# A change to a kernel

A Trainium2 kernel in raw Bass. Each change is traced through the code before it is run; then its result is given, and at the end why.

## The inputs

From the reference program:

~~~python
D_MODEL = 1024
BATCH = 1
SEQ = 512
DEPTH = 2
DEC_BATCH = 1
DEC_SEQ = 256
PAST_LEN = 128
GRID_W = 64
HEAD_DIM = 64
ROPE_THETA = 10000.0
NORM_EPS = 1e-6
Q_BLOCK = 128
A_Q_HEADS = 4
A_KV_HEADS = 2
CONV_CH = 256
CONV_WIDTH = 31
C_Q_HEADS = 4
C_KV_HEADS = 2
WINDOW = 128
GLA_HEADS = 4
GLA_DK = 64
GLA_DV = 64
GLA_RANK = 16
GLA_TAU = 16.0
GLA_CHUNK = 64
N_BRANCH = 4
BRANCH_W = 256
N_EXPERTS = 16
EXPERT_FF = 1024
EC_CAPACITY = 2
PLE_DIM = 256
A_COLS = (A_Q_HEADS + 2 * A_KV_HEADS) * HEAD_DIM
B_COLS = 2 * CONV_CH
C_COLS = (C_Q_HEADS + 2 * C_KV_HEADS) * HEAD_DIM
D_COLS = GLA_HEADS * (2 * GLA_DK + 2 * GLA_DV) + 2 * GLA_RANK
G_COLS = N_BRANCH * D_MODEL
IN_COLS = A_COLS + B_COLS + C_COLS + D_COLS + G_COLS
kernel_name = 'hybrid_parallel_encoder_ec_moe'
F32 = jnp.float32
~~~

The reference program's inputs, by name, type and shape:

~~~text
x_prompt: float32 [1, 512, 1024]
x_sample: float32 [1, 256, 1024]
p_prompt: float32 [2, 1, 512, 256]
p_sample: float32 [2, 1, 256, 256]
norm_mix: float32 [2, 1024]
w_in: float32 [2, 1024, 6688]
qk_norm: float32 [2, 2, 64]
sink_logit: float32 [2, 4]
conv_dw: float32 [2, 31, 256]
conv_dw_b: float32 [2, 256]
conv_ln_g: float32 [2, 256]
conv_ln_b: float32 [2, 256]
gla_w2: float32 [2, 2, 16, 256]
gla_b2: float32 [2, 2, 256]
gla_norm: float32 [2, 64]
w_branch: float32 [2, 4, 256, 1024]
w_out: float32 [2, 1024, 1024]
norm_ffn: float32 [2, 1024]
w_router: float32 [2, 1024, 16]
w_gate_e: float32 [2, 16, 1024, 1024]
w_up_e: float32 [2, 16, 1024, 1024]
w_down_e: float32 [2, 16, 1024, 1024]
norm_ple: float32 [2, 1024]
w_ple_gate: float32 [2, 1024, 1024]
w_ple_proj: float32 [2, 256, 1024]
norm_final: float32 [1024]
~~~

## The kernel

This version passes the check below. Parts that the changes do not touch are left out, as marked.

~~~python
from contextlib import ExitStack
import concourse.bass as bass
from concourse import mybir
import numpy as np
F32 = mybir.dt.float32
F32R = mybir.dt.float32r
I32 = mybir.dt.int32
U32 = mybir.dt.uint32
ALU = mybir.AluOpType
ACT = mybir.ActivationFunctionType
AX = mybir.AxisListType
DEPTH, D, SEQ, DEC = 2, 1024, 512, 256
TOK = SEQ + DEC
NT = TOK // 128
GROUPS = [(0, SEQ // 128), (SEQ // 128, NT)]
TILE_GROUP = [GROUPS[0]] * (SEQ // 128) + [GROUPS[1]] * (DEC // 128)
KT = D // 128
HD = 64
EPS = 1e-6
UC = 2592
IN_COLS = UC + 4 * D
NCH = 6
CW = UC // NCH
NB = 4
NE, CAPP, CAPS = 16, 2 * SEQ // 16, 2 * DEC // 16
CAP = CAPP + CAPS
# ... lines 27 to 32 left out
QA, KA, VA, UB, UG, QC, KC, VC, QD, KD, VD, RD, ZL = (
    0, 256, 384, 512, 768, 1024, 1280, 1408, 1536, 1792, 2048, 2304, 2560)
ES = 24
S_W, S_G, S_O, S_E = 0, 4 * NCH, 4 * NCH + 8, 4 * NCH + 16
S_P = S_E + ES * NE
SPL = S_P + 16
R_W, R_G, R_O, R_E, R_P = 0, 3, 4, 5, 5 + 16
# ... lines 40 to 48 stand in the diff
TPL = T_N2 + 12
C_O, C_P, CPL = 6, 8, 12
AA_P, AAPL = 36, 48
AD_P, ADPL = 12, 24
K_ID = 0
# ... lines 54 to 60 left out
def shape_constants():
# ... lines 62 to 92 left out
    sp = np.concatenate([-ts, ts], 1)
# ... lines 94 to 96 left out
def build(nc, x_p, x_s, p_p, p_s, norm_mix, w_in, qk_norm, sink, conv_w, conv_b, ln_g, ln_b, gla_w2, gla_b2,
# ... lines 98 to 100 left out
    with ctx:
# ... lines 102 to 106 left out
        g_d = nc.dram_tensor("gate_logits", [NF, 128, TOK], F32).ap()
        h2_d = nc.dram_tensor("h2_rows", [TOK, D], F32).ap()
        cst = sb("cst", [128, K_N])
        ident = cst[:, K_ID:K_ID + 128]
# ... lines 111 to 117 left out
        w2b = sb("w2b", [33, 512])
# ... lines 119 to 127 left out
        rqk = sb("rqk", [128, NT, 6])
        bns = sb("bns", [128, NT, 6])
        bnv = sb("bnv", [128, NT, 2])
        oss = sb("oss", [128, NT, 4])
        eps1, eps64 = sb("eps1", [128, 1]), sb("eps64", [128, 1])
# ... lines 133 to 143 left out
        raw = [at(f"raw{i}", [128, 1024], R0 + i * 4096) for i in range(RAW)]
# ... lines 145 to 158 left out
        ublk = u[:, :, 0:2048].rearrange("p t (b h n) -> p t b h n", h=2, n=256)
        urblk = ur[:, :, 0:2048].rearrange("p t (b h n) -> p t b h n", h=2, n=256)
        gates0 = at("gates0", [128, NB, NT, 128], M0 + 4 * 8192)
        gates = (gates0, u[:, :, 2048:2560].rearrange("p t (i n) -> p i t n", n=128))
# ... lines 163 to 192 left out
        def mix(name, shape, dt=F32):
            n = 4
            for v in shape[1:]:
                n *= v
            off = m_at[0]
            m_at[0] = (off + n + 31) // 32 * 32
            assert m_at[0] <= M0 + MIX, name
            return at(name, shape, off, dt)
# ... lines 201 to 208 left out
        s1 = mix("s1", [128, 384])
        s2 = mix("s2", [128, 384])
        s3 = mix("s3", [128, 384])
# ... lines 212 to 220 left out
        rA = mix("rA", [128, 2, 6, 2, HD])
# ... lines 222 to 236 left out
        def qk_bank(kind):
            b = 2 * (kind == "C")
            return (PS[:, b, :].rearrange("p (h n) -> p h n", n=128),
                    PS[:, b + 1, 0:256].rearrange("p (g n) -> p g n", n=128))
        m_at[0] = M0
        la = mix("la", [128, NT, 512])
        kvs = mix("kvs", [128, 2 * NT, 4, HD])
        E3 = mix("E3", [128, 3, 512])
        TT = mix("TT", [128, 3, 512])
        att = mix("att", [128, 2, 512])
        dec = mix("dec", [128, NT, 8])
        zlT = mix("zlT", [33, 128])
        osq = mix("osq", [128, 256])
        PS = ctx.enter_context(nc.psum_tensor("PS", [128, 8, 512], F32))
        s_cst = sem("s_cst")
        s_raw = [sem(f"s_raw{i}") for i in range(ES)]
        s_hi = sem("s_hi")
        s_lo = sem("s_lo")
# ... lines 255 to 261 left out
        s_ssq, s_rqk = sem("s_ssq"), sem("s_rqk")
        s_bn, s_bnr = sem("s_bn"), sem("s_bnr")
        s_oss, s_or = sem("s_oss"), sem("s_or")
        s_xn = sem("s_xn")
        s_tp = sem("s_tp")
        s_thi = sem("s_thi")
        s_tlo = sem("s_tlo")
        s_acc = sem("s_acc")
        s_ea = sem("s_ea")
# ... lines 271 to 286 left out
        s_zs = sem("s_zs")
        s_zr = sem("s_zr")
# ... lines 289 to 295 left out
        s_g = [sem(f"s_g{i}") for i in range(11)]
        s_scan = sem("s_scan")
        s_h = [sem(f"s_h{i}") for i in range(10)]
        s_od = sem("s_od")
        s_fraw = [sem(f"s_fraw{i}") for i in range(FRAW)]
        s_fhi = sem("s_fhi")
        s_flo = sem("s_flo")
        s_fused = sem("s_fused")
        s_fev = sem("s_fev")
        s_fout = [sem(f"s_fout{i}") for i in range(2)]
        s_gl = [[sem(f"s_gl{n}_{i}") for i in range(NB)] for n in range(2)]
# ... lines 307 to 309 left out
        s_ga1, s_ga2 = sem("s_ga1"), sem("s_ga2")
        s_mg = sem("s_mg")
# ... lines 312 to 330 left out
        w_br_f = w_branch.rearrange("l b k n -> (l b k) n")
# ... lines 332 to 338 left out
        def cols(tile, nk, n):
            return tile[:, 0:nk * n].rearrange("p (k n) -> p k n", n=n)
# ... lines 341 to 346 stand in the diff
            return (s_ptA, l * 24 + m + 1) if m < 24 else (s_ptC, l * 24 + m - 24 + 1)
        def wait_alone(eng, sem_, value):
            value = eng.to_reg(value)
            eng.wait_ge(s_cst, 16)
            eng.wait_ge(sem_, value)
# ... lines 352 to 357 left out
        def _(sp):
            sp.dma_start(cst[:], consts).then_inc(s_cst, 16)
# ... lines 360 to 363 left out
            def load(step, j, src, r0, nk, c0, n):
                sp.wait_ge(s_lo, step + 1)
                fetch(j % RAW, src, r0, nk, c0, n)
            for t in range(2):
                sp.wait_ge(s_xin[t], 16)
            for l in range(DEPTH):
# ... lines 370 to 373 left out
                def load_gate(f):
                    if f < FRAW:
                        sp.wait_ge(s_lo, l * SPL + (S_G + RAW))
                    else:
                        sp.wait_ge(s_flo, l * NF + (f - FRAW + 1))
# ... lines 379 to 409 stand in the diff
                def expert(e, s):
                    if s < 16:
                        fetch(s, (wg_f, wu_f)[s // 4 % 2], l * (NE * D) + e * D + s % 4 * 256, 2, s // 8 * 512, 512)
# ... lines 413 to 415 left out
                for s in range(ES):
                    if s < RAW:
                        sp.wait_ge(s_lo, l * SPL + (S_E + s + 1))
                    elif s < RAW + 12:
                        sp.wait_ge(s_rt, l + 1)
                    expert(0, s)
                with sp.Fori(0, NE - 1) as e:
                    for s in range(ES):
                        sp.wait_ge(s_lo, l * SPL + e * ES + (S_E + s + 1 + RAW))
# ... lines 425 to 570 left out
        def _(act):
# ... lines 572 to 580 left out
            def hi(step, j, w, rounds):
                hi_part(step, j % RAW, w, l * LAND + ((rounds + j // RAW) * 16 + 16))
            def gate_hi(l, f):
                act.wait_ge(s_fraw[f % FRAW], l * (16 * len(range(f % FRAW, NF, FRAW))) + (f // FRAW * 16 + 16))
                act.wait_ge(s_fused, l * NF + f + 1)
                A(fhi[f % FSPLIT][:], raw[f % FRAW][:].rearrange("p (k n) -> p k n", n=128), ACT.Copy).then_inc(s_fhi, 1)
            def gate_out(l, f):
                act.wait_ge(s_fused, l * NF + (f + 1 + FSPLIT))
                if f >= 2:
                    act.wait_ge(s_fout[f % 2], l * (8 * NF) + f // 2 * 16)
                b = gate_bank(f)
                A(fout[f % 2], PS[:, b:b + 2, :].rearrange("p a n -> p (a n)")[:, 0:TOK], ACT.Copy).then_inc(s_fev, 1)
# ... lines 593 to 599 left out
            def t_hi(j, dst, src):
                act.wait_ge(s_tp, j + 1)
                A(dst, src, ACT.Copy).then_inc(s_thi, 1)
# ... lines 603 to 613 left out
            for l in range(DEPTH):
                norm(l, 0, T_N0, hT[0])
                def u_out(ck, t):
                    accumulated(act, l * CPL + ck, l * SPL + ck * 4 + 3, t)
                    A(u[:, t, bass.ds(ck * CW, CW)], PS[:, t, 0:CW], ACT.Copy).then_inc(s_ea, 1)
# ... lines 619 to 621 left out
                def w_chunk(ck, j, ahead):
                    for n in range(3 if ahead else 0):
                        hi_w(ck, j, 4 + n)
                    for t in range(NT):
                        u_out(ck, t)
                    if ahead:
# ... lines 628 to 647 stand in the diff
                            act.wait_ge(s_zr, l * NT + t + 1)
                        q, k = qk_bank(kind)
# ... lines 650 to 665 left out
                for n in range(49):
# ... lines 667 to 677 left out
                    if n >= 1 and unit(n - 1)[0] == "C":
# ... lines 679 to 683 left out
                        if h == 3:
                            act.wait_ge(s_sk, l * NT + t + 1)
                            A(es[:, 4 * t:4 * t + 4], sk[:, 4 * t:4 * t + 4], ACT.Exp).then_inc(s_es, 1)
                gate_hi(l, F_CONV + 1)
                act.wait_ge(s_bn, l + 1)
                A(bnv[:, :, 1], bnv[:, :, 1], ACT.Sqrt, bias=eps1[:]).then_inc(s_bnr, 1)
                for t in range(NT):
                    act.wait_ge(s_zn, l * NT + t + 1)
                    A(u[:, t, UB:UB + 256], zn[:, t % 2, :], ACT.Silu).then_inc(s_ob, 1)
                    if t == 1:
                        gate_out(l, F_CONV)
                        gate_hi(l, F_GLA)
# ... lines 696 to 701 stand in the diff
                    old = (TT if n % 2 == 0 else E3)
                    if n < NT:
                        act.wait_ge(s_g[0], l * NT + n + 1)
                        A(zlT[0:32, :], PS[0:32, 0, 0:128], ACT.Copy).then_inc(s_g[1], 1)
# ... lines 706 to 712 stand in the diff
                        A(buf[:, 0, :], PS[:, 1, :], ACT.Abs)
                        act.drain()
                        A(buf[:, 0, :], buf[:, 0, :], ACT.Exp, scale=-1.0)
                        act.drain()
# ... lines 717 to 722 stand in the diff
                for t in range(NT):
                    act.wait_ge(s_h[0], l * NT + t + 1)
                    A(E3[:, 0, :], PS[:, 0, :], ACT.Exp)
# ... lines 726 to 748 stand in the diff
                            act.wait_ge(s_gl[g % 2][i], l * 64 + (g // 2 * 16 + 16))
                            A(gates[g % 2][:, i], gates[g % 2][:, i], ACT.Sigmoid).then_inc(s_sg, 1)
                    if g >= 1:
                        hi(l * SPL + (S_G + g + 3), g + 3, 1024, R_G)
                        act.wait_ge(s_mg, l * 8 + g)
# ... lines 754 to 813 left out
        def _(dve):
# ... lines 815 to 818 left out
            def lo(step, j, w, slots=RAW):
                dve.wait_ge(s_hi, step + 1)
                V.tensor_tensor(wlo[j % SPLIT][:, 0:w], raw[j % slots][:, 0:w], whi[j % SPLIT][:, 0:w].bitcast(F32),
                                ALU.subtract).then_inc(s_lo, 1)
            def gate_lo(l, f):
                dve.wait_ge(s_fhi, l * NF + f + 1)
                V.tensor_tensor(flo[f % FSPLIT][:], raw[f % FRAW][:].rearrange("p (k n) -> p k n", n=128),
                                fhi[f % FSPLIT][:].bitcast(F32), ALU.subtract).then_inc(s_flo, 1)
            def t_lo(j, dst, src, hi_part):
                dve.wait_ge(s_thi, j + 1 + 2)
                V.tensor_tensor(dst, src, hi_part.bitcast(F32), ALU.subtract).then_inc(s_tlo, 1)
            def tbank(j, n=4, w=128):
                return PS[:, 6 + j % 2, 0:n * w].rearrange("p (k n) -> p k n", n=w)
            def normalise(l3, sq, st, t):
# ... lines 833 to 838 left out
                V.scalar_tensor_tensor(rows[:, t, :], rows[:, t, :], rs[:, t:t + 1], gain[:], ALU.mult,
                                       ALU.mult).then_inc(s_xn, 1)
# ... lines 841 to 850 left out
            def bc(ap, n):
                return ap.unsqueeze(2).broadcast_to([128, ap.shape[1], n])
            def heads(ap):
                return ap.rearrange("p (h d) -> p h d", d=HD)
# ... lines 855 to 877 stand in the diff
                    for pair in range(2):
                        qp = q_pair(kind, pair, t)[64:128]
                        V.tensor_tensor(qp, q[64:128, 2 * pair:2 * pair + 2, :], qp.bitcast(F32), ALU.subtract)
                    kl = k_lo(kind)[:, :, t * 128:(t + 1) * 128]
                    for g in range(2):
# ... lines 883 to 891 stand in the diff
                    sn_ = cst[:, K_RA + 256 + pt * HD:K_RA + 256 + (pt + 1) * HD]
                    x = u[:, t, QA:QA + 384]
                    V.tensor_tensor(heads(s2[:]), heads(x), bc(rqk[:, t, :], HD), ALU.mult)
# ... lines 895 to 898 left out
                    for hf in range(2):
                        o, i_ = 16 * hf, 16 * (1 - hf)
                        V.tensor_tensor(s3[:].rearrange("p (h a d) -> p h a d", a=2, d=32)[:, :, :, o:o + 16],
                                        s2[:].rearrange("p (h a d) -> p h a d", a=2, d=32)[:, :, :, i_:i_ + 16],
                                        sn_.rearrange("p (a d) -> p a d", d=32)[:, :, o:o + 16].unsqueeze(1)
                                        .broadcast_to([128, 6, 2, 16]), ALU.mult)
                    dve.drain()
                    if t >= 2:
# ... lines 907 to 913 stand in the diff
                qk_lo("A", NT - 1)
                qk_lo("C", NT - 1)
# ... lines 916 to 919 left out
                def tap(n):
                    k, c = n // 2, n % 2
                    z = zT[:, c, k:k + AW]
                    if k == 0:
                        V.tensor_scalar(zacc[:, c, :], z, cw[:, c, 0:1], cb[:, c:c + 1], ALU.mult,
                                        ALU.add).then_inc(s_conv, 1)
# ... lines 926 to 986 left out
                for t in range(NT):
# ... lines 988 to 992 left out
                    V.tensor_tensor(zn[:, t % 2, :], zn[:, t % 2, :], lng[:], ALU.mult)
                    dve.drain()
# ... lines 995 to 1000 stand in the diff
                    buf = (E3 if n % 2 == 0 else TT)
                    old = (TT if n % 2 == 0 else E3)
                    if n >= 1:
                        m = n - 1
                        dve.wait_ge(s_g[6], l * NT + m + 1)
                        V.tensor_tensor(old[:, 1, :].rearrange("p (a n) -> p a n", a=2),
                                        u[:, m, KD:KD + 256].unsqueeze(1).broadcast_to([128, 2, 256]),
                                        old[:, 1, :].rearrange("p (a n) -> p a n", a=2), ALU.mult).then_inc(s_g[7], 1)
                    if n < NT:
                        dve.wait_ge(s_g[3], l * NT + n + 1)
                        V.scalar_tensor_tensor(la[:, n, :], PS[:, 1, :], 0.0, buf[:, 0, :], ALU.min,
                                               ALU.subtract).then_inc(s_g[4], 1)
                        gate_lo(l, F_GLA + n + 1)
                    if n >= 1:
                        dve.wait_ge(s_g[8], l * NT + m + 1)
                        for c in range(2):
# ... lines 1017 to 1022 stand in the diff
                        if r >= c1_ - c0:
# ... lines 1024 to 1035 left out
                for n in range(NT + 1):
                    m = n - 1
                    if n >= 1:
                        wait_alone(dve, s_h[6], l * NT + m + 1)
# ... lines 1040 to 1045 stand in the diff
                            e = E3[:, k, :].rearrange("p (a n) -> p a n", a=2)
# ... lines 1047 to 1054 stand in the diff
                        for par in range(2):
                            V.tensor_copy(ob[:, :, par, :], PS[:, (5, 2)[par], 0:128].rearrange("p (a d) -> p a d", d=HD))
                        dve.drain().then_inc(s_h[9], 1)
                    if n < NT:
                        dve.wait_ge(s_h[3], l * NT + n + 1)
                        V.tensor_copy(TT[:, 2, :], PS[:, 4, :]).then_inc(s_h[5], 1)
                    if n >= 1:
# ... lines 1062 to 1087 stand in the diff
                        for i in range(NB):
                            dve.wait_ge(s_sg, l * 32 + 4 * g + i + 1)
                            if i < NB - 1:
                                dve.wait_ge(s_br[i], l * 8 + g + 1)
                            else:
                                dve.wait_ge(s_used, l * SPL + (S_G + g + 1 + SPLIT))
                            G = gates[g % 2][:, i]
                            V.tensor_tensor(G, G, PS[:, 2 * i:2 * i + 2, :].rearrange("p a n -> p (a n)")[:, 0:TOK]
                                            .rearrange("p (t n) -> p t n", n=128), ALU.mult).then_inc(s_gm[i], 1)
# ... lines 1097 to 1190 left out
        def _(pe):
# ... lines 1192 to 1194 left out
            def transposes(j, b, blocks, free, np_=128, w=128):
                sm_, v = free
                pe.wait_ge(sm_, v)
                for n, x in enumerate(blocks):
                    m = nc.tensor.transpose(PS[:, 6 + b, n * np_:(n + 1) * np_], x, ident[0:np_, 0:np_])
                m.then_inc(s_tp, 1)
# ... lines 1201 to 1238 left out
            def gate_step(l, f, k0=0, k1=KT):
                if k0 == 0:
                    pe.wait_ge(s_flo, l * NF + f + 1)
                    pe.wait_ge(s_fev, l * NF + f + 1)
                for k in range(k0, k1):
                    m = transposed(gate_bank(f), [w[f % FSPLIT][:, k, :] for w in (fhi, flo)],
                                   [lambda a, b, x=x: x[:, k, a * 128:b * 128] for x in hT], k == 0, k == KT - 1)
                if k1 == KT:
                    m.then_inc(s_fused, 1)
# ... lines 1248 to 1251 left out
            for l in range(DEPTH):
                norm(l, 0, T_N0)
                wait_alone(pe, s_tlo, l * TLL + lo_count(T_N0 + 11) + 2)
                with pe.Fori(0, NCH // 2) as i:
                    for j in range(2):
                        chunk(l * SPL + i * 8 + 4 * j, CW, lambda t: (s_ea, l * AAPL + i * 12 + (j * 6 + t + 1)))
                gate_step(l, F_ROPE)
# ... lines 1259 to 1265 stand in the diff
                        if t >= 1:
                            pe.wait_ge(low, l * NT + t)
# ... lines 1268 to 1274 left out
                for t in range(NT):
                    if t in (2, 4):
                        gate_step(l, F_Z + t // 2 - 1)
                    pe.wait_ge(s_zr, l * NT + t + 1)
# ... lines 1279 to 1285 left out
                for n in range(50):
# ... lines 1287 to 1298 left out
                    if 1 <= n <= 48:
# ... lines 1300 to 1304 left out
                        for k in range(nk):
                            mm = nc.tensor.transpose(PS[:, 2 + m % 2, k * 128:(k + 1) * 128],
                                                     P[:, m % 2, k * 128:(k + 1) * 128], ident)
                        mm.then_inc(s_pt, 1)
                    if n >= 2:
# ... lines 1310 to 1315 left out
                        for k in range(nk):
                            mm = nc.tensor.matmul(PS[:, 4 + (m // 4) % 2, h * HD:(h + 1) * HD],
                                                  PT[:, m % 2, k * 128:(k + 1) * 128], u[:, k0 + k, v0:v0 + HD],
                                                  start=k == 0, stop=k == nk - 1)
                        mm.then_inc(s_pv, 1)
                pe.wait_ge(s_conv, l * (2 * CONVW) + 2 * CONVW)
                pe.wait_ge(s_o, l * 12 + 12)
                for t in range(NT):
                    a0 = t * 128 + (PAD if t >= 4 else 0)
                    for c in range(2):
                        m = nc.tensor.transpose(PS[:, t, c * 128:(c + 1) * 128], zacc[:, c, a0:a0 + 128], ident)
# ... lines 1327 to 1332 stand in the diff
                    m = n - 1
                    if n < NT:
# ... lines 1335 to 1354 stand in the diff
                            pe.wait_ge(s_g[9], l * NT + n - 1)
                        old = (TT if n % 2 == 0 else E3)
                        for c in range(2):
                            cr = slice(64 * c, 64 * c + 64)
                            for d in range(2):
                                for h in range(4):
                                    mm = nc.tensor.matmul(
                                        PS[64 * (h % 2):64 * (h % 2) + 64, 4 + c, (2 * d + h // 2) * HD:(2 * d + h // 2 + 1) * HD],
                                        old[cr, 1, d * 256 + h * HD:d * 256 + (h + 1) * HD],
                                        u[cr, m, VD + h * HD:VD + (h + 1) * HD], start=True, stop=True)
                        mm.then_inc(s_g[8], 1)
                gate_step(l, F_SCAN)
                pe.wait_ge(s_scan, l + 1)
                for n in range(NT + 1):
                    m = n - 1
                    if n < NT:
                        if n >= 1:
                            pe.wait_ge(s_h[1], l * NT + n)
                        if n >= 2:
                            pe.wait_ge(s_h[7], l * NT + n - 1)
                        for b, k in ((0, 1), (1, 0)):
                            for d in range(2):
                                mm = nc.tensor.matmul(PS[:, b, d * 256:(d + 1) * 256], cum[3 * d + k],
                                                      la[:, n, d * 256:(d + 1) * 256], start=True, stop=True)
                        mm.then_inc(s_h[0], 1)
                        gate_step(l, F_GLB + n, 0, KT // 2)
                    if n >= 1:
                        pe.wait_ge(s_h[4], l * NT + n)
                        pe.wait_ge(s_h[5], l * NT + n)
                        if n < NT:
                            pe.wait_ge(s_h[1], l * NT + n + 1)
                        for par in range(2):
                            g = slice(64 * par, 64 * par + 64)
                            for k in range(4):
                                mm = nc.tensor.matmul(PS[:, par, k * 128:(k + 1) * 128],
                                                      TT[g, 1, k * 128:(k + 1) * 128], TT[g, 0, k * 128:(k + 1) * 128],
                                                      start=True, stop=True)
# ... lines 1392 to 1397 stand in the diff
                            pe.wait_ge(s_h[9], l * NT + n - 1)
                        ga, gb = TILE_GROUP[m]
                        for par in range(2):
                            g = slice(64 * par, 64 * par + 64)
                            for p in range(2):
                                h = 2 * p + par
                                ob = PS[:, (5, 2)[par], p * HD:(p + 1) * HD]
                                for d in range(2):
                                    k = 2 * d + p
                                    mm = nc.tensor.matmul(ob, att[:, par, k * 128:(k + 1) * 128],
                                                          u[:, m, VD + h * HD:VD + (h + 1) * HD],
                                                          start=d == 0, stop=False, skip_group_check=True)
                                for d in range(2):
                                    k = 2 * d + p
                                    for c in range(2):
# ... lines 1413 to 1415 left out
                                        mm = nc.tensor.matmul(
# ... lines 1417 to 1420 left out
                        mm.then_inc(s_h[8], 1)
                    if n < NT:
                        pe.wait_ge(s_h[2], l * NT + n + 1)
                        if n >= 1:
                            pe.wait_ge(s_h[9], l * NT + n)
                        for b in range(3):
                            for k in range(4):
# ... lines 1428 to 1447 stand in the diff
                                           [lambda a, b, h=h: urblk[:, a:b, i, h, c] for h in (1, 0)], k == 0, k == 1)
                        m.then_inc(s_br[i] if i < NB - 1 else s_used, 1)
# ... lines 1450 to 1454 left out
                def router(t):
                    pe.wait_ge(s_thi, l * TPL + (T_N1 + 2 * t + 2 + 2))
                    for k in range(KT):
                        mm = nc.tensor.matmul(PS[:, 2, t * NE:(t + 1) * NE], hTf[:, k, t * 128:(t + 1) * 128],
# ... lines 1459 to 1461 left out
                for t in range(NT - 2, NT):
                    mm = router(t)
                mm.then_inc(s_rt, 1)
                pe.wait_ge(s_af, l + 1)
                for t in range(NT):
                    b, o = (3, t) if t < 4 else (4, t - 4)
                    mm = nc.tensor.transpose(PS[0:NE, b, o * 128:(o + 1) * 128], lg[:, t, :], ident)
                mm.then_inc(s_aft, 1)
                wait_alone(pe, s_pick, l + 1)
                for n in range(2):
                    mm = nc.tensor.transpose(PS[0:CAP, 5, n * NE:(n + 1) * NE], pick[:, n, :], ident[0:NE, 0:NE])
# ... lines 1473 to 1518 left out
    kind, t, h = ("A", "C")[n // 24], n % 24 // 4, n % 4
# ... lines 1520 to 1538 left out
        args.append(nc.dram_tensor(name, a.shape, mybir.dt.from_np(a.dtype), kind="ExternalInput").ap())
# ... lines 1540 to 1544 left out
~~~

## The check

Each version is built for the chip and then run in the instruction-level simulator with its race detector on. The run must end, and the outputs must be finite and agree with the reference within bounds. A version can fail by a data race, a semaphore race, a deadlock, NaN or inf, wrong values, a read of memory that it has not written, or a refusal by the build. The simulator fills memory that was never written with NaN and refuses most reads of bytes that still belong to an earlier tile.

## Change 1, to the kernel above

~~~diff
--- before.py
+++ after.py
@@ -40,9 +40,11 @@
 LAND = (R_P + 2) * 16
 RAW, SPLIT = 8, 4
 NF, FRAW, FSPLIT = NB * D // 128, 3, 2
-F_ROPE, F_Z, F_ATT, F_CONV, F_GLA, F_SCAN, F_GLB = 0, 6, 8, 17, 19, 25, 26
+F_ROPE, F_Z, F_ATT, F_CONV, F_GLA, F_SCAN, F_GLB, F_TAIL = 0, 5, 7, 16, 18, 24, 25, 31
 F_UNITS = [n for n in range(44) if n >= 16 or n % 2 == 0]
 T_N0, T_G, T_N1 = 0, 12, 24
+T_UNITS = [("AB", 0), ("AB", 1), ("C", 0), ("AB", 2), ("AB", 3), ("C", 1), ("AB", 4), ("AB", 5), ("C", 2),
+           ("D", 0), ("D", 1), ("D", 2)]
 T_E = T_N1 + 12
 T_P = T_E + 4 * NE + 2
 T_N2 = T_P + 6
@@ -341,6 +343,22 @@
         def lo_count(j):
             return j + 1 if j < T_N1 else j + 1 - 12
         TLL = TPL - 12
+        def branch_units(n):
+            return [k for k, (kind, m) in enumerate(T_UNITS)
+                    if (kind == "AB" and m == n) or (kind == "C" and 2 * m + 1 == n)]
+        def branch_bank(k):
+            kind, m = T_UNITS[k]
+            return PS[:, (4, 3, 5)[m] if kind == "D" else 3, :].rearrange("p (k n) -> p k n", n=256)
+        def branch_src(k, h):
+            kind, m = T_UNITS[k]
+            if kind == "AB":
+                return [ublk[:, m, b, 0, h * 128:(h + 1) * 128] for b in (0, 1)]
+            return [ublk[:, t, 2 if kind == "C" else 3, 0, h * 128:(h + 1) * 128] for t in (2 * m, 2 * m + 1)]
+        def branch_dst(k, part):
+            kind, m = T_UNITS[k]
+            if kind == "AB":
+                return urblk[:, m, 0:2, part, :]
+            return urblk[:, 2 * m:2 * m + 2, 2 if kind == "C" else 3, part, :]
         def gate_bank(f):
             return 6
         def pt_done(l, m):
@@ -379,31 +397,42 @@
                     sp.dma_start(raw[f % FRAW][:].rearrange("p (k n) -> p k n", n=128),
                                  w_in_f[bass.ds(l * D, D), UC + f % NB * D + f // NB * 128:UC + f % NB * D + f // NB * 128 + 128]
                                  .rearrange("(k p) n -> p k n", p=128)).then_inc(s_fraw[f % FRAW], 16)
+                def load_branch(g):
+                    sp.wait_ge(s_lo, l * SPL + (S_G + g + 1))
+                    sp.dma_start(raw[g][:].rearrange("p (k n) -> p k n", n=128),
+                                 w_br_f[bass.ds(l * (NB * 256), NB * 256), g * 128:(g + 1) * 128]
+                                 .rearrange("(k p) n -> p k n", p=128)).then_inc(s_raw[g], 16)
+                def load_gates(g):
+                    for i in range(NB):
+                        if g >= 2:
+                            sp.wait_ge((s_mg, s_ga1, s_ga2, s_mg)[i], l * 8 + (g - 1))
+                        sp.dma_start(gates[g % 2][:, i], g_d[g * NB + i].rearrange("p (t n) -> p t n", n=128)
+                                     ).then_inc(s_gl[g % 2][i], 16)
                 for f in range(FRAW):
                     load_gate(f)
                 for f in range(NF):
                     if f + FRAW < NF:
                         load_gate(f + FRAW)
+                    if f == NF - 1:
+                        sp.wait_ge(s_flo, l * NF + NF)
+                        for g in range(FRAW):
+                            load_branch(g)
+                        sp.wait_ge(s_fout[0], l * (8 * NF) + 8 * NF)
+                        sp.wait_ge(s_fout[1], l * (8 * NF) + 8 * NF - 16)
+                        sp.wait_ge(s_h[8], l * NT + NT)
+                        load_gates(0)
                     sp.wait_ge(s_fev, l * NF + f + 2)
                     sp.dma_start(g_d[f], fout[f % 2]).then_inc(s_fout[f % 2], 16)
-                wait_alone(sp, s_flo, l * NF + NF)
-                wait_alone(sp, s_fused, l * NF + NF + FSPLIT)
+                sp.wait_ge(s_fused, l * NF + NF + FSPLIT)
+                sp.wait_ge(s_od, 2 * l + 2)
+                load_gates(1)
                 for n in range(2):
-                    wait_alone(sp, s_fout[n], l * (8 * NF) + 8 * NF)
-                for g in range(8):
-                    sp.wait_ge(s_lo, l * SPL + (S_G + g + 1))
-                    sp.dma_start(raw[g][:].rearrange("p (k n) -> p k n", n=128),
-                                 w_br_f[bass.ds(l * (NB * 256), NB * 256), g * 128:(g + 1) * 128]
-                                 .rearrange("(k p) n -> p k n", p=128)).then_inc(s_raw[g], 16)
-                for g in range(10):
+                    sp.wait_ge(s_fout[n], l * (8 * NF) + 8 * NF)
+                for g in range(FRAW, 8):
+                    load_branch(g)
+                for g in range(2, 10):
                     if g < 8:
-                        for i in range(NB):
-                            if g < 2:
-                                sp.wait_ge(s_od, l + 1)
-                            else:
-                                sp.wait_ge((s_mg, s_ga1, s_ga2, s_mg)[i], l * 8 + (g - 1))
-                            sp.dma_start(gates[g % 2][:, i], g_d[g * NB + i].rearrange("p (t n) -> p t n", n=128)
-                                         ).then_inc(s_gl[g % 2][i], 16)
+                        load_gates(g)
                     if g >= 2:
                         j = g - 2
                         load(l * SPL + (S_O + j), j, w_out_f, l * D + (j % 4) * 256, 2, (j // 4) * 512, 512)
@@ -628,20 +657,22 @@
                         hi_w(ck, j, 7)
                 for n in range(4):
                     hi(l * SPL + n, n, 2 * CW, R_W)
-                with act.Fori(0, 2) as i:
-                    for j in range(2):
-                        w_chunk(i * 2 + j, 4 * j, True)
-                w_chunk(4, 0, True)
+                for ck in range(5):
+                    w_chunk(ck, 4 * (ck % 2), True)
+                    if ck == 1:
+                        act.wait_ge(s_ssq, l + 1)
+                        A(rqk[:], rqk[:], ACT.Sqrt, bias=eps64[:]).then_inc(s_rqk, 1)
+                    if ck == 2:
+                        act.drain()
+                        for t in range(NT):
+                            A(u[:, t, UG:UG + 256], u[:, t, UG:UG + 256], ACT.Sigmoid).then_inc(s_zs, 1)
                 act.wait_ge(s_lo, l * SPL + (S_G + RAW))
                 gate_hi(l, 0)
                 w_chunk(5, 4, False)
                 for t in range(NT):
-                    A(u[:, t, UG:UG + 256], u[:, t, UG:UG + 256], ACT.Sigmoid).then_inc(s_zs, 1)
-                act.wait_ge(s_ssq, l + 1)
-                A(rqk[:], rqk[:], ACT.Sqrt, bias=eps64[:]).then_inc(s_rqk, 1)
-                for t in range(NT):
-                    gate_hi(l, t + 1)
-                    gate_out(l, t)
+                    if t < NT - 1:
+                        gate_hi(l, t + 1)
+                        gate_out(l, t)
                     for kind, landed, done in (("A", s_tA, s_qA), ("C", s_tC, s_qC)):
                         act.wait_ge(landed, l * NT + t + 1)
                         if kind == "C":
@@ -696,6 +727,8 @@
                 gate_out(l, F_CONV + 1)
                 A(u[:, :, RD:RD + 256], u[:, :, RD:RD + 256], ACT.Silu)
                 act.drain().then_inc(s_g[10], 1)
+                def branch_hi(k):
+                    t_hi(l * TPL + (T_G + k), branch_dst(k, 1), branch_bank(k))
                 act.wait_ge(s_az, l + 1)
                 for n in range(NT + 1):
                     buf = (E3 if n % 2 == 0 else TT)
@@ -706,7 +739,7 @@
                     if n >= 1:
                         act.wait_ge(s_g[5], l * NT + n)
                         A(old[:, 1, :], PS[:, 2, :], ACT.Exp)
-                        A(dec[:, n - 1, :], PS[:, 3, 0:8], ACT.Exp)
+                        A(dec[:, n - 1, :], PS[:, 0, 128:136], ACT.Exp)
                         act.drain().then_inc(s_g[6], 1)
                     if n < NT:
                         act.wait_ge(s_g[2], l * NT + n + 1)
@@ -717,6 +750,8 @@
                         A(buf[:, 0, :], buf[:, 0, :], ACT.Ln, bias=1.0).then_inc(s_g[3], 1)
                         gate_hi(l, F_GLA + n + 1)
                         gate_out(l, F_GLA + n)
+                        for k in branch_units(n):
+                            branch_hi(k)
                 gate_hi(l, F_GLB)
                 gate_out(l, F_SCAN)
                 act.wait_ge(s_scan, l + 1)
@@ -726,23 +761,25 @@
                     A(E3[:, 1, :], PS[:, 0, :], ACT.Exp, scale=-1.0)
                     A(E3[:, 2, :], PS[:, 1, :], ACT.Exp)
                     act.drain().then_inc(s_h[1], 1)
-                    if t < NT - 1:
-                        gate_hi(l, F_GLB + t + 1)
+                    gate_hi(l, F_GLB + t + 1)
                     gate_out(l, F_GLB + t)
                     act.wait_ge(s_h[3], l * NT + t + 1)
                     A(TT[:, 0, :], PS[:, 2, :], ACT.Copy)
                     A(TT[:, 1, :], PS[:, 3, :], ACT.Copy)
                     act.drain().then_inc(s_h[4], 1)
-                act.wait_ge(s_oss, l + 1)
-                A(oss[:], oss[:], ACT.Sqrt, bias=eps64[:]).then_inc(s_or, 1)
-                for c in range(2):
-                    if c == 1:
-                        act.wait_ge(s_od, l + 1)
-                        for n in range(4):
-                            hi(l * SPL + (S_G + n), n, 1024, R_G)
-                    for t in range(NT):
-                        t_hi(l * TPL + (T_G + 6 * c + t), urblk[:, t, 2 * c:2 * c + 2, 1, :],
-                             PS[:, 6 + t % 2, :].rearrange("p (k n) -> p k n", n=256))
+                act.wait_ge(s_oss, 2 * l + 1)
+                A(oss[:, 0:4], oss[:, 0:4], ACT.Sqrt, bias=eps64[:]).then_inc(s_or, 1)
+                branch_hi(9)
+                branch_hi(10)
+                act.wait_ge(s_oss, 2 * l + 2)
+                A(oss[:, 4:6], oss[:, 4:6], ACT.Sqrt, bias=eps64[:]).then_inc(s_or, 1)
+                act.wait_ge(s_h[8], l * NT + NT)
+                hi(l * SPL + S_G, 0, 1024, R_G)
+                branch_hi(11)
+                hi(l * SPL + (S_G + 1), 1, 1024, R_G)
+                hi(l * SPL + (S_G + 2), 2, 1024, R_G)
+                gate_out(l, F_TAIL)
+                hi(l * SPL + (S_G + 3), 3, 1024, R_G)
                 for g in range(9):
                     if g < 8:
                         for i in range(NB):
@@ -855,23 +892,29 @@
             dve.wait_ge(s_cst, 16)
             for l in range(DEPTH):
                 norm(l, 0, T_N0)
-                with dve.Fori(0, NCH // 2) as i:
-                    for j in range(8):
-                        lo(l * SPL + i * 8 + j, j, 2 * CW)
+                for ck in range(NCH):
+                    for n in range(4):
+                        lo(l * SPL + ck * 4 + n, (ck % 2) * 4 + n, 2 * CW)
+                    if ck == 1:
+                        dve.wait_ge(s_ea, l * AAPL + 6 + 6)
+                        for t in range(NT):
+                            x = u[:, t, QA:QA + 384]
+                            sq = rA[:, t % 2, 0:3].rearrange("p h a d -> p (h a d)")
+                            V.tensor_tensor(sq, x, x, ALU.mult)
+                            dve.drain()
+                            V.tensor_reduce(rqk[:, t, :], heads(sq), AX.X, ALU.add)
+                        dve.drain().then_inc(s_ssq, 1)
+                    if ck == 3:
+                        dve.wait_ge(s_rqk, l + 1)
+                        V.reciprocal(rqk[:], rqk[:])
+                        for t in range(NT):
+                            dve.wait_ge(s_zs, l * NT + t + 1)
+                            V.tensor_tensor(u[:, t, UB:UB + 256], u[:, t, UB:UB + 256], u[:, t, UG:UG + 256],
+                                            ALU.mult).then_inc(s_zr, 1)
                 gate_lo(l, 0)
                 dve.wait_ge(s_smallx, l + 1)
                 dve.wait_ge(s_ea, l * AAPL + 36 + 6)
                 dve.wait_ge(s_used, l * SPL + (S_G + SPLIT))
-                for t in range(NT):
-                    x = u[:, t, QA:QA + 384]
-                    V.tensor_tensor(s3[:] if t % 2 else s1[:], x, x, ALU.mult)
-                    dve.drain()
-                    V.tensor_reduce(rqk[:, t, :], heads(s3[:] if t % 2 else s1[:]), AX.X, ALU.add)
-                dve.drain().then_inc(s_ssq, 1)
-                for t in range(NT):
-                    dve.wait_ge(s_zs, l * NT + t + 1)
-                    V.tensor_tensor(u[:, t, UB:UB + 256], u[:, t, UB:UB + 256], u[:, t, UG:UG + 256],
-                                    ALU.mult).then_inc(s_zr, 1)
                 def qk_lo(kind, t):
                     dve.wait_ge(s_qA if kind == "A" else s_qC, l * NT + t + 1)
                     q, k = qk_bank(kind)
@@ -883,9 +926,6 @@
                         m = V.tensor_tensor(kl[:, g:g + 1, :], k[:, g:g + 1, :], k_hi(kind, g, t, t + 1).bitcast(F32),
                                             ALU.subtract)
                     m.then_inc(s_lA if kind == "A" else s_lC, 1)
-                dve.wait_ge(s_rqk, l + 1)
-                V.reciprocal(rqk[:], rqk[:])
-                dve.drain()
                 for t in range(NT):
                     pt = t - TILE_GROUP[t][0]
                     cs_ = cst[:, K_RA + pt * HD:K_RA + (pt + 1) * HD]
@@ -907,7 +947,8 @@
                         dve.wait_ge(s_tA, l * NT + t - 1)
                     V.tensor_tensor(rA[:, t % 2], twice(s1), twice(s3), ALU.add)
                     dve.drain().then_inc(s_rA, 1)
-                    gate_lo(l, t + 1)
+                    if t < NT - 1:
+                        gate_lo(l, t + 1)
                     if t >= 1:
                         qk_lo("A", t - 1)
                         qk_lo("C", t - 1)
@@ -995,6 +1036,14 @@
                     V.tensor_tensor(zn[:, t % 2, :], zn[:, t % 2, :], lnb[:], ALU.add).then_inc(s_zn, 1)
                     if t == 3:
                         gate_lo(l, F_GLA)
+                def branch_lo(k):
+                    t_lo(l * TPL + (T_G + k), branch_dst(k, 0), branch_bank(k), branch_dst(k, 1))
+                od4 = u[:, :, QD:QD + 256].rearrange("p t (h d) -> p t h d", d=HD)
+                def od_norm(a, b):
+                    V.reciprocal(oss[:, a:b, :], oss[:, a:b, :])
+                    dve.drain()
+                    V.tensor_tensor(od4[:, a:b], od4[:, a:b], oss[:, a:b, :].unsqueeze(3).broadcast_to([128, b - a, 4, HD]),
+                                    ALU.mult).then_inc(s_od, 1)
                 dve.wait_ge(s_g[10], l + 1)
                 dve.wait_ge(s_az, l + 1)
                 for n in range(NT + 1):
@@ -1017,6 +1066,9 @@
                             V.tensor_copy(kvs[:, 2 * m + c, :, :],
                                           PS[:, 4 + c, 0:256].rearrange("p (a n) -> p a n", n=HD))
                         dve.drain().then_inc(s_g[9], 1)
+                    if n < NT:
+                        for k in branch_units(n):
+                            branch_lo(k)
                 for r in range(1, 8):
                     for (a, b) in GROUPS:
                         c0, c1_ = 2 * a, 2 * b
@@ -1040,6 +1092,9 @@
                         for par in range(2):
                             V.copy_predicated(att[:, par, :], cst[:, K_GM:K_GM + 512].bitcast(I32), PS[:, par, :])
                         dve.drain().then_inc(s_h[7], 1)
+                    if n == NT:
+                        dve.wait_ge(s_or, 2 * l + 1)
+                        od_norm(0, 4)
                     if n < NT:
                         dve.wait_ge(s_h[1], l * NT + n + 1)
                         for k, (src, f) in enumerate(((QD, 0.125), (KD, 1.0), (QD, 0.125))):
@@ -1047,8 +1102,7 @@
                             V.scalar_tensor_tensor(e, u[:, n, src:src + 256].unsqueeze(1).broadcast_to([128, 2, 256]),
                                                    f, e, ALU.mult, ALU.mult)
                         dve.drain().then_inc(s_h[2], 1)
-                        if n < NT - 1:
-                            gate_lo(l, F_GLB + n + 1)
+                        gate_lo(l, F_GLB + n + 1)
                     if n >= 1:
                         dve.wait_ge(s_h[8], l * NT + m + 1)
                         ob = u[:, m, QD:QD + 256].rearrange("p (a h d) -> p a h d", h=2, d=HD)
@@ -1062,26 +1116,19 @@
                         V.tensor_tensor(osq[:], u[:, m, QD:QD + 256], u[:, m, QD:QD + 256], ALU.mult)
                         dve.drain()
                         V.tensor_reduce(oss[:, m, :], heads(osq[:]), AX.X, ALU.add)
-                        if n == NT:
+                        if m in (3, NT - 1):
                             dve.drain().then_inc(s_oss, 1)
                         ot = u[:, m, QD:QD + 256]
                         V.tensor_tensor(heads(ot), heads(ot), gng[:].unsqueeze(1).broadcast_to([128, 4, HD]), ALU.mult)
                         dve.drain()
                         V.tensor_tensor(ot, ot, u[:, m, RD:RD + 256], ALU.mult)
-                def t_lo_branches(c, t):
-                    t_lo(l * TPL + (T_G + 6 * c + t), urblk[:, t, 2 * c:2 * c + 2, 0, :],
-                         PS[:, 6 + t % 2, :].rearrange("p (k n) -> p k n", n=256), urblk[:, t, 2 * c:2 * c + 2, 1, :])
-                od4 = u[:, :, QD:QD + 256].rearrange("p t (h d) -> p t h d", d=HD)
-                dve.wait_ge(s_or, l + 1)
-                V.reciprocal(oss[:], oss[:])
-                dve.drain()
-                V.tensor_tensor(od4, od4, oss[:].unsqueeze(3).broadcast_to([128, NT, 4, HD]),
-                                ALU.mult).then_inc(s_od, 1)
-                for t in range(NT):
-                    t_lo_branches(0, t)
-                for t in range(NT):
-                    t_lo_branches(1, t)
-                for n in range(4):
+                branch_lo(9)
+                branch_lo(10)
+                dve.wait_ge(s_or, 2 * l + 2)
+                od_norm(4, 6)
+                lo(l * SPL + S_G, 0, 1024)
+                branch_lo(11)
+                for n in range(1, 4):
                     lo(l * SPL + (S_G + n), n, 1024)
                 for g in range(9):
                     if g < 8:
@@ -1259,7 +1306,7 @@
                 pe.wait_ge(s_ea, l * AAPL + 36 + 6)
                 pe.wait_ge(s_fev, l * NF + 2)
                 for t in range(NT):
-                    if t > 0:
+                    if 0 < t < NT - 1:
                         gate_step(l, F_ROPE + t)
                     for kind, r, made, low, done in (("A", rA, s_rA, s_lA, s_tA), ("C", rC, s_rC, s_lC, s_tC)):
                         pe.wait_ge(made, l * NT + t + 1)
@@ -1327,6 +1374,14 @@
                     m.then_inc(s_zb, 1)
                 for f in range(2):
                     gate_step(l, F_CONV + f)
+                def branch_transposes(k):
+                    if k < 9:
+                        pe.wait_ge(s_tlo, l * TLL + (T_G + k + 2))
+                    out = branch_bank(k)
+                    for h in range(2):
+                        for n, x in enumerate(branch_src(k, h)):
+                            mm = nc.tensor.transpose(out[:, n, h * 128:(h + 1) * 128], x, ident)
+                    mm.then_inc(s_tp, 1)
                 pe.wait_ge(s_az, l + 1)
                 cum = [cst[:, K_CUM + n * 128:K_CUM + (n + 1) * 128] for n in range(6)]
                 for n in range(NT + 1):
@@ -1335,20 +1390,26 @@
                         pe.wait_ge(s_ob, l * NT + NT)
                         if n >= 1:
                             pe.wait_ge(s_g[1], l * NT + n)
+                        if n >= 2:
+                            pe.wait_ge(s_g[6], l * NT + n - 1)
                         nc.tensor.transpose(PS[0:32, 0, 0:128], u[:, n, ZL:ZL + 32], ident).then_inc(s_g[0], 1)
                     if n >= 1:
                         pe.wait_ge(s_g[4], l * NT + n)
                         for d in range(2):
                             nc.tensor.matmul(PS[:, 2, d * 256:(d + 1) * 256], cum[3 * d + 2],
                                              la[:, m, d * 256:(d + 1) * 256], start=True, stop=True)
+                    if n < NT:
+                        pe.wait_ge(s_g[1], l * NT + n + 1)
+                        nc.tensor.matmul(PS[:, 1, :], zlT[0:33, :], w2b[0:33, :], start=True, stop=True).then_inc(s_g[2], 1)
+                    if n >= 1:
                         for k in range(4):
-                            mm = nc.tensor.matmul(PS[:, 3, 2 * k:2 * k + 2], la[:, m, k * 128:(k + 1) * 128],
+                            mm = nc.tensor.matmul(PS[:, 0, 128 + 2 * k:130 + 2 * k], la[:, m, k * 128:(k + 1) * 128],
                                                   cst[:, K_IND:K_IND + 2], start=True, stop=True)
                         mm.then_inc(s_g[5], 1)
                     if n < NT:
-                        pe.wait_ge(s_g[1], l * NT + n + 1)
-                        nc.tensor.matmul(PS[:, 1, :], zlT[0:33, :], w2b[0:33, :], start=True, stop=True).then_inc(s_g[2], 1)
                         gate_step(l, F_GLA + n)
+                        for k in branch_units(n):
+                            branch_transposes(k)
                     if n >= 1:
                         wait_alone(pe, s_g[7], l * NT + n)
                         if n >= 2:
@@ -1392,6 +1453,8 @@
                         mm.then_inc(s_h[6], 1)
                     if n < NT:
                         gate_step(l, F_GLB + n, KT // 2, KT)
+                    else:
+                        gate_step(l, F_TAIL, 0, 2)
                     if n >= 1:
                         pe.wait_ge(s_h[7], l * NT + n)
                         if n >= 2:
@@ -1428,20 +1491,22 @@
                                 mm = nc.tensor.transpose(PS[:, 2 + b, k * 128:(k + 1) * 128],
                                                          E3[:, b, k * 128:(k + 1) * 128], ident)
                         mm.then_inc(s_h[3], 1)
-                wait_alone(pe, s_fev, l * NF + NF + 1)
-                for c in range(2):
-                    if c == 1:
-                        wait_alone(pe, s_od, l + 1)
-                    for t in range(NT):
-                        transposes(None, t % 2, [ublk[:, t, 2 * c + k // 2, 0, (k % 2) * 128:(k % 2) * 128 + 128]
-                                                 for k in range(4)], (s_tlo, l * TLL + (T_G + 6 * c + t + 1)))
-                pe.wait_ge(s_tlo, l * TLL + (T_G + 12 + 2))
+                pe.wait_ge(s_od, 2 * l + 1)
+                branch_transposes(9)
+                branch_transposes(10)
+                gate_step(l, F_TAIL, 2, KT)
+                pe.wait_ge(s_od, 2 * l + 2)
+                branch_transposes(11)
                 for g in range(8):
                     pe.wait_ge(s_lo, l * SPL + (S_G + g + 1 + RAW))
                     w = [x[g % SPLIT][:].rearrange("p (k n) -> p k n", n=128) for x in (whi, wlo)]
                     for i in range(NB):
                         if g >= 1:
                             pe.wait_ge(s_gm[i], l * 8 + g)
+                        elif i < 3:
+                            pe.wait_ge(s_tlo, l * TLL + (T_G + (9, 11, 12)[i] + 2))
+                        else:
+                            pe.wait_ge(s_fev, l * NF + NF + 1)
                         for k in range(2):
                             c = slice(k * 128, (k + 1) * 128)
                             m = transposed(2 * i, [x[:, 2 * i + k, :] for x in w],
~~~

### Trace

1. The diff, hunk by hunk.
- Constants: F_Z to F_GLB each drop by one, F_TAIL=31 is new, and T_UNITS lists 12 transpose units.
- Helpers: branch_units, branch_bank (PSUM bank 3, or 4/3/5 for D), branch_src, branch_dst.
- SP: load_branch and load_gates; branch weights 0..2 and gates 0 and 1 load earlier, on s_flo, s_fout, s_h[8], s_od.
- ACT: the chunk loop is unrolled; Sqrt of rqk follows ck 1, Sigmoid of UG follows ck 2; the gate at t=NT-1 is dropped.
- ACT in the scan preparation: dec is read from bank 0, columns 128:136; branch_hi per n; at the end oss is split in two.
- DVE: squares into rA, rqk reciprocal at ck 3, z product at ck 3, branch_lo per n, od_norm in two halves.
- PE: branch_transposes per n, dec matmuls into bank 0, F_TAIL in two parts, per-branch waits before the output matmuls.

2. Gate numbering. The rope loop now does F_ROPE+0..4 (t=1..4 after the step 0), F_Z=5 gives 5 and 6, F_ATT=7 through 15 is nine, F_CONV=16 and 17, F_GLA=18..23, F_SCAN=24, F_GLB=25..30, F_TAIL=31. That makes 32 = NF. ACT's gate_hi(F_GLB+t+1) at t=5 is gate 31, matching DVE's gate_lo(F_GLB+n+1) at n=5. The numbering is whole.

3. Early rqk work. DVE at ck 1 waits s_ea for 12 outputs, so both chunks 0 and 1 of u are written; QA..QA+384 lies in columns 0..431, chunk 0. ACT has already issued all of w_chunk(1) when it waits s_ssq, so neither holds the other. UG, columns 768..1023, lies in chunks 1 and 2, and ACT's `act.drain()` stands after w_chunk(2) and before Sigmoid. DVE at ck 3 first does its four lo steps, whose hi parts ACT issues within w_chunk(2), and then waits s_rqk and s_zs. This makes progress.

4. Does the reciprocal of rqk without its drain reach a reader too soon? The first reader is `heads(x), bc(rqk[:, t, :], HD)`, after the lo steps of ck 4 and 5 and after `dve.wait_ge(s_used, l * SPL + (S_G + SPLIT))`. That PE count rests on DVE's later s_lo increments, so those lo instructions are finished. The VectorE queue is strict FIFO by the Trainium skill's PSUM page, so the reciprocal is well past. Whether rA's bytes are free at ck 1 depends on layout in left-out lines.

5. Bank 0, shared by the zl transpose and dec. PE at n waits s_g[1]>=n and, for n>=2, s_g[6]>=n-1, so ACT's read of dec for the previous trip has ended before the transpose. The dec matmuls stand after `pe.wait_ge(s_g[1], l * NT + n + 1)`, so ACT has read zl of trip n. At n=6 no zl is written. For n=6 bank 2 is rewritten after s_g[4]>=6, which follows ACT's s_g[3] of trip 5, which follows ACT's drain with s_g[6]. Different start=True groups in the bank do not accumulate, so cleared bits cost nothing.

6. Units per trip. branch_units(n) takes AB with m==n and C with 2m+1==n:
- n=0: [0]
- n=1: [1, 2]
- n=2: [3]
- n=3: [4, 5]
- n=4: [6]
- n=5: [7, 8]

Every unit 0..8 uses bank 3, so each transpose must wait for the previous unit's lo.

7. The offset of s_tlo. The removed lines waited `l * TLL + (T_G + 12 + 2)` for all of 12 norm and 12 branch units; a smaller offset than 2 would never meet it, and the wait after norm is likewise `lo_count(T_N0 + 11) + 2` for 12 units. So the semaphore carries an initial 2, though the increments that give it are in left-out lines. The new `pe.wait_ge(s_tlo, l * TLL + (T_G + k + 2))` hence means: units 0..k-1 have finished their lo. For l=0, k=0: 14, the 12 norm units, met. k=1: 15, also branch_lo(0). k=2: 16, also branch_lo(1).

8. Trip n=0. PE issues the zl transpose, the bank 1 matmul, gate_step(18), branch_transposes(0). ACT at n=0 copies zl, forms the log, does gate_hi(19), gate_out(18), branch_hi(0). DVE at n=0 does s_g[4], gate_lo(19), and then branch_lo(0), with no s_g[8] wait as n>=1 is false. s_tlo reaches 15.

9. Trip n=1 on PE, in issue order: zl transpose; bank 2 matmuls; bank 1 matmul with s_g[2]; dec matmuls with s_g[5]; `gate_step(l, F_GLA + n)`; `for k in branch_units(n): branch_transposes(k)` with k=1 and then k=2; only afterwards `wait_alone(pe, s_g[7], l * NT + n)` and the 16 kvs matmuls ending in `mm.then_inc(s_g[8], 1)`. Unit 1 passes at 15. Unit 2 waits for 16, that is, for branch_lo(1).

10. Trip n=1 on DVE: s_g[6]>=1, product with s_g[7]; s_g[3]>=2, la with s_g[4], gate_lo(20); then `dve.wait_ge(s_g[8], l * NT + m + 1)` with m=0, so 1; then the kvs copies and s_g[9]; and only then `for k in branch_units(n): branch_lo(k)`, with k=1, 2. The lo of unit 1 therefore stands behind s_g[8]>=1.

11. Is there another source for either side? s_g[8] is raised in the printed code only by the kvs matmuls, first in PE trip 1, once per n=1..6, which agrees with `l * NT + m + 1`. branch_lo for k<9 is called only in that one DVE place. Could ACT raise s_tlo? Its t_hi raises s_thi only; s_tlo is raised by DVE's t_lo. So PE stands in branch_transposes(2) for s_tlo 16, DVE stands for s_g[8] 1, and each wait precedes on its own in-order queue the instruction that the other needs. The cycle is closed on every schedule, in layer 0.

12. The other engines do not break it. ACT in trip 1 does branch_hi(1) and then waits s_tp for unit 2, which PE never issues. SP waits on `s_fev`, which ACT's gate_out raises, and stays behind. Trips with a single unit, n=2 and 4, would pass, since their previous lo ends in an earlier DVE trip; n=3 and 5 repeat the pattern of n=1.

13. The rest, briefly. The D part: od_norm(0,4) waits s_or 2l+1, ACT raises it after s_oss 2l+1, DVE raises that at m=3, two trips earlier; no cycle. F_TAIL accumulates in bank 6 while units 9 and 10 go to banks 4 and 3; separate banks. These places come after the stop and do not matter to the first failure.

14. Weighing. Steps 9 to 11 give a certain circular wait between PE and DVE at n=1 of the GLA preparation loop. A possible earlier race, on the placement of rA, rests on unseen lines and nothing printed shows it. The forecast is a deadlock: PE waits for branch_lo(1) on s_tlo while DVE waits for s_g[8].

Verdict before the run: it deadlocks (chance of passing: 3 in 100).

### Result

The version deadlocked.

~~~text
DeadlockException: Deadlock detected!
simulate(): machine quiescent with 20 timeline(s) still parked — deadlock:
  core 0 I-10142: parked on SemWait { wait: SyncWait { sync_type: semaphore, id: 148, ant_name: Some("s_tlo"), wait_mode: sem_ge_imm, wait_value: Some(16), wait_reg: None }, receive_overhead_ns: 29 }
  core 0 I-1301: parked on SemWait { wait: SyncWait { sync_type: semaphore, id: 230, ant_name: Some("s_gm0"), wait_mode: sem_ge_imm, wait_value: Some(1), wait_reg: None }, receive_overhead_ns: 8 }
  core 0 I-2428: parked on SemWait { wait: SyncWait { sync_type: semaphore, id: 146, ant_name: Some("s_tp"), wait_mode: sem_ge_imm, wait_value: Some(15), wait_reg: None }, receive_overhead_ns: 8 }
[cut]
~~~

## Trying a fix

Steps 9 to 11 found it: `I-10142`, parked on `s_tlo` 16, is unit 2 waiting for `branch_lo(1)`, and `s_tp` 15 is ACT's `branch_hi(2)`. A repair must put the lo parts ahead of DVE's `s_g[8]` wait, which covers trips 3 and 5 too.

~~~diff
--- before.py
+++ after.py
@@ -1061,4 +1061,6 @@
                                                ALU.subtract).then_inc(s_g[4], 1)
                         gate_lo(l, F_GLA + n + 1)
+                        for k in branch_units(n):
+                            branch_lo(k)
                     if n >= 1:
                         dve.wait_ge(s_g[8], l * NT + m + 1)
@@ -1067,7 +1069,4 @@
                                           PS[:, 4 + c, 0:256].rearrange("p (a n) -> p a n", n=HD))
                         dve.drain().then_inc(s_g[9], 1)
-                    if n < NT:
-                        for k in branch_units(n):
-                            branch_lo(k)
                 for r in range(1, 8):
                     for (a, b) in GROUPS:
~~~

In trip 1 `branch_lo(1)` now needs only ACT's `branch_hi(1)`, so unit 2 starts, PE reaches the kvs matmuls and `s_g[8]` rises. The unit order and every count stay the same, and all nine lo parts still precede `s_scan`. The remaining risk is a fault hidden behind the stop: the D units, the early gate loads, or layer 1 with its doubled `s_od` count. The printed waits there appear sound, so a pass is likely. Chance of passing: 86 in 100.

The patched version failed with a data race.

~~~text
RaceCondition: Single-core race (core 0)
WRITE(gates0_92) without proper synchronization with prior op WRITE(osq_141) which is DVE instruction #576, but this WRITE is only synchronized with DVE instructions through #571. The current op is SDMA packets on HWDGE queue of SP (qSPDynamicHW) engines 0,1,2,3,4,5,6,7,8,9,10,11,12,13,14,15 (#93 on engine 0).
Prior Instruction I-5662 : DVE TensorTensor out=[dt.float32@osq_141_set:[[256, 128], [1, 256]]] in=[dt.float32@u_76_set+14496:[[15552, 128], [1, 256]], dt.float32@u_76_set+14496:[[15552, 128], [1, 256]]] op=AluOpType.mult 
Current Instruction I-359 :  SP DMACopy out=[dt.float32@gates0_92_set+1536:[[3072, 128], [1, 768]]] in=[dt.float32@gate_logits_set+196608:[[768, 128], [1, 768]]] queue=qSPDynamicHW mode=Copy oob_is_err=True cce_op=AluOpType.bypass single_packet=False ant_dge_precooked=True  update:S[s_gl0_2]+=16
~~~

### A second try, on top of the first

The first deadlock is gone; a race that it hid now shows. `I-359` is `load_gates(0)` for i=2: its source offset 196608 is 2*128*768. The prior write `I-5662` is `V.tensor_tensor(osq[:], ...)` for m=5, as 14496 = 5*2592+1536. `gates0` starts at M0+32768 and holds 12288 bytes; summing the printed `mix` sizes puts `osq` at 41664 to 42688, inside it. The change moved the load from `s_od` to `s_h[8]` at `l * NT + NT`, which counts PE's last matmuls, but DVE writes and reads `osq` only after its own wait on that count. A repair needs a DVE signal after the last `osq` read. `s_oss` at `2 * l + 2`, raised by the drain behind that reduce, is the earliest printed one.

~~~diff
--- before.py
+++ after.py
@@ -421,4 +421,5 @@
                         sp.wait_ge(s_fout[1], l * (8 * NF) + 8 * NF - 16)
                         sp.wait_ge(s_h[8], l * NT + NT)
+                        sp.wait_ge(s_oss, 2 * l + 2)
                         load_gates(0)
                     sp.wait_ge(s_fev, l * NF + f + 2)
~~~

The drain behind `s_oss` follows the last square and its reduce, so all four parts of `gates0` come after `osq`. TT and att under `gates0` stay covered by `s_h[8]`. The new wait closes no cycle: DVE reaches that drain with ACT's first `s_or`, before anything that needs gate 31's store or the early loads. A further overlap in unprinted layout or in layer 1 remains possible, but a pass is likely. Chance of passing: 84 in 100.

The patched version passed the check.

The run confirms both cures in the simulator; the patched version was not run on a chip. The new wait makes the `s_h[8]` wait redundant and also holds back parts 0 and 1 of `gates0`, whose bytes do not touch `osq`.

"A repair must put the lo parts ahead" is false: transposing after the kvs matmuls also breaks the cycle. "The printed waits there appear sound" was false for the gate load. "A repair needs a DVE signal after the last `osq` read" is too strict: placing `osq` before `TT`, at bytes outside `gates0`, would need none.

## Why change 1 failed

The deciding rule comes from the code: two in-order queues stop for good when, on each, an unmet wait precedes the increment that the other's wait needs, and nothing else supplies it. Before the change all branch transposes stood after the scan loop, clear of the kvs handover.

The second fault's rule: a load into aliased bytes must follow the last use on every engine. The old wait on `s_od` gave that; PE's last count does not cover DVE work that itself waits on that count.

A chip would likely hang on the first fault too (not run): the Trainium skill's page on debugging hangs lists unsatisfiable semaphore waits as a cause.

The trace in hindsight. The trace reached the cause of the deadlock; steps 9 to 11 decided it.

Step 13 is incomplete in "F_TAIL accumulates in bank 6": `gate_out` reads `PS[:, b:b + 2, :]`, so the gate uses bank 7 as well. Units 9 and 10 in banks 4 and 3 stay apart.

Step 7 inferred the initial 2 of s_tlo past left-out lines; the printed wait of 16 fits it. Step 4's doubt about rA is settled as far as the check goes: the patched version leaves the lines on rA as they are and passed.

Step 3 is false in "for 12 outputs, so both chunks 0 and 1 of u are written". The later wait `l * AAPL + 36 + 6` stands after only 36 chunk outputs, and PE's first chunk already waits for s_ea of 1 to 6, so s_ea likely carries an initial 6. The wait of 6 + 6 then covers the six outputs of chunk 0 alone, which is enough, as QA..QA+384 lies in chunk 0.

The trace missed osq. Step 1 lists the earlier gate loads, but no step compares the bytes of `gates0` with the tiles that DVE still uses after s_h[8].

To carry over. When one buffer, such as a PSUM bank, is handed between engines several times in one loop trip, list each engine's waits and increments in issue order for a trip with more than one unit, and check that no wait for a unit's release precedes an increment which the releasing engine awaits before that release. When a load moves earlier, check its new wait against the last use of every earlier tile that shares its bytes.
